# A change to a kernel

A Trainium2 kernel in raw Bass. Each change is traced through the code before it is run; then its result is given, and at the end why.

## The inputs

From the reference program:

~~~python
D_MODEL = 1024
BATCH = 1
SEQ = 2048
DEPTH = 1
DEC_BATCH = 8
DEC_SEQ = 8
PAST_LEN = 4096
PAGE_SIZE = 128
SSM_WIDTH = D_MODEL // 2
SSM_GROUP = 16
N_SSM_GROUPS = SSM_WIDTH // SSM_GROUP
SSM_STATE = 64
ATTN_WIDTH = D_MODEL - SSM_WIDTH
HEAD_DIM = 64
N_HEADS = ATTN_WIDTH // HEAD_DIM
N_KV_HEADS = 2
GQA = N_HEADS // N_KV_HEADS
KV_WIDTH = N_KV_HEADS * HEAD_DIM
IN_WIDTH = SSM_WIDTH + ATTN_WIDTH + 2 * KV_WIDTH
WINDOW = 128
BLOCK = 128
NUM_BUCKETS = 32
MAX_DISTANCE = 128
N_EXPERT_GROUPS = 4
EXPERTS_PER_GROUP = 4
N_EXPERTS = N_EXPERT_GROUPS * EXPERTS_PER_GROUP
TOP_K = 2
D_EXPERT = 256
N_MOD = 6
EPS = 1e-6
NEG_INF = -1e30
kernel_name = "hymba_s5_swa_sink_hmoe_decode_step"
~~~

The reference program's inputs, by name, type and shape:

~~~text
x_prompt: float32 [1, 2048, 1024]
x_sample: float32 [8, 8, 1024]
cache_k: float32 [1, 8, 128, 2, 64]
cache_v: float32 [1, 8, 128, 2, 64]
state_ssm_re: float32 [1, 8, 32, 64]
state_ssm_im: float32 [1, 8, 32, 64]
c_prompt: float32 [1, 1024]
c_sample: float32 [8, 1024]
rel_bias_table: float32 [32, 8]
w_ada: float32 [1, 1024, 6144]
b_ada: float32 [1, 6144]
g_pre_mix: float32 [1, 1024]
g_post_mix: float32 [1, 1024]
g_pre_ffn: float32 [1, 1024]
g_post_ffn: float32 [1, 1024]
w_in: float32 [1, 1024, 1280]
ssm_lam_re: float32 [1, 32, 64]
ssm_lam_im: float32 [1, 32, 64]
ssm_log_dt: float32 [1, 32]
ssm_b_re: float32 [1, 32, 64, 16]
ssm_b_im: float32 [1, 32, 64, 16]
ssm_c_re: float32 [1, 32, 16, 64]
ssm_c_im: float32 [1, 32, 16, 64]
ssm_d: float32 [1, 512]
w_glu: float32 [1, 512, 512]
b_glu: float32 [1, 512]
attn_sinks: float32 [1, 8]
g_ssm_out: float32 [1, 512]
g_attn_out: float32 [1, 512]
w_out: float32 [1, 1024, 1024]
w_group_router: float32 [1, 1024, 4]
b_group_router: float32 [1, 4]
w_expert_router: float32 [1, 1024, 4, 4]
b_expert_router: float32 [1, 4, 4]
w_exp_gate: float32 [1, 16, 1024, 256]
w_exp_up: float32 [1, 16, 1024, 256]
w_exp_down: float32 [1, 16, 256, 1024]
~~~

## The kernel

This version passes the check below. Parts that the changes do not touch are left out, as marked.

~~~python
import math
from contextlib import ExitStack
import numpy as np
import concourse.bass as bass
from concourse import mybir
F32 = mybir.dt.float32
F32R = mybir.dt.float32r
BF16 = mybir.dt.bfloat16
I32 = mybir.dt.int32
U32 = mybir.dt.uint32
ALU = mybir.AluOpType
ACT = mybir.ActivationFunctionType
AX = mybir.AxisListType
P = 128
D = 1024
# ... lines 16 to 20 left out
NT = NPT + 1
# ... lines 22 to 27 left out
NG, GC, NST = 32, 16, 64
L = 8
NCH = SEQ // L
WIN = 128
NBUCKET = 32
NH, NKV, GQ = 8, 2, 4
NE, EPG, NEG_ = 16, 4, 4
DE = 256
EPS = 1e-6
MASKED = -1e30
class Semaphores:
# ... lines 39 to 42 left out
    def get(self, name):
        self.held.append(self.nc.alloc_semaphore(name=name))
# ... lines 45 to 62 left out
    def sem(self, name):
        return self.top.get(f"{self.tag}_{name}")
# ... lines 65 to 68 left out
        self.area, self.at = area, at
        own = lambda name, a, shape: nc.alloc_sbuf_tensor_at(f"route_{name}", shape, F32, offset=at + a * D * 4)
        self.wgu, self.wd, self.o = own("wgu", 0, [P, 12 * D]), own("wd", 12, [P, 6 * D]), own("o", 18, [P, 2, D])
# ... lines 72 to 78 left out
        self.rc, self.before = (s.stack.enter_context(s.nc.sbuf_tensor(f"route_{n}", [P, w], F32, side="right")) for n, w in (("rc", RCW), ("before", P)))
# ... lines 80 to 87 left out
        self.eng, self.sem, self.base, self.n = eng, sem, 0, 0
# ... lines 89 to 95 left out
def three_products(nc, out, hi, lo, w_hi, w_lo, first, final):
    nc.tensor.matmul(out, hi, w_hi, start=first, stop=False)
    nc.tensor.matmul(out, hi, w_lo, start=False, stop=False)
    return nc.tensor.matmul(out, lo, w_hi, start=False, stop=final)
# ... lines 100 to 124 left out
def front(nc, T, top, cT):
    with Stage(nc, top, "fr") as s:
# ... lines 127 to 131 left out
        hi, lo = (hl[:, :, n, :].rearrange("p b (k n) -> p b k n", k=KD) for n in range(2))
# ... lines 133 to 150 left out
        st = s.sb("st", [P, 4, 4])
# ... lines 152 to 175 left out
        stored = [s.sem("st_even"), s.sem("st_odd")]
# ... lines 177 to 276 left out
        def _(pool):
# ... lines 278 to 284 left out
            for h in range(2):
                at = 64 + 32 * h
# ... lines 287 to 324 left out
        def _(act):
# ... lines 326 to 356 left out
            def out(t):
                act.wait_ge(rstd_ready, t + 2 if t else 1)
                if t:
                    act.wait_ge(stored[(t + 1) % 2], (t + 1) // 2 * 16)
                for c, (c0, n) in enumerate(cols):
                    act.wait_ge(mm_done, t * 3 + c + 1)
                    A(proj[:, (t + 1) % 2, c0:c0 + n], ps_m[:, c, 0:n], ACT.Copy, scale=st[:, (t + 1 if t else 0) % 4, 3:4]).then_inc(out_a, 1)
# ... lines 364 to 383 left out
            def split(k):
                act.wait_ge(w_in[k], 16)
                A(whi[:, k, :], raw[k], ACT.Copy, scale=gcol[:, k:k + 1]).then_inc(rounded, 1)
# ... lines 387 to 537 left out
        def _(dve):
# ... lines 539 to 666 left out
            def power_tables():
                up, down = slice(0, NST), slice(NST, P)
# ... lines 669 to 825 left out
        self.loaded, self.masked, self.widened, self.done, self.moved = (s.sem(n) for n in ("tab_loaded", "masked", "widened", "bias_done", "bias_moved"))
# ... lines 827 to 902 left out
def s5(nc, T, top, cT, first, proj_stored):
    with Stage(nc, top, "s5") as s:
# ... lines 905 to 911 left out
        A, B = s.sb("A", [P, 2, NCH + DB]), s.sb("B", [P, 2, NCH])
# ... lines 913 to 923 left out
        turned, added, g_ready, a_ready, b_ready, h_ready = (s.sem(n) for n in ("turned", "added", "g_ready", "a_ready", "b_ready", "h_ready"))
# ... lines 925 to 1012 left out
            def out(g):
                act.wait_ge(y_done, g + 1)
                if g >= 2:
                    act.wait_ge(y_flipped, g - 1)
                C(yT[:, g % 2, :], ps_v[:, 0:NCH + DB], ACT.Copy).then_inc(yT_ready, 1)
# ... lines 1018 to 1126 left out
        def _(dve):
# ... lines 1128 to 1139 left out
            def scan(g):
# ... lines 1141 to 1150 left out
                vec.tensor_copy(ss[:, :, g:g + 1], ps_s[:, par, NCH:NCH + DB].unsqueeze(2)).then_inc(turned, 1)
                dve.wait_ge(turned, g * 3 + 3)
# ... lines 1153 to 1159 left out
                vec.tensor_tensor(A[:, par, 1:NCH], G[:, par, 0:NCH - 1], cos[:, 0:NCH - 1], ALU.mult).then_inc(a_ready, 1)
# ... lines 1161 to 1176 left out
            dve.wait_ge(turned, 3 * NG)
# ... lines 1178 to 1185 left out
RG = 32
PIECES = 4
class MixingWeights:
    def __init__(self, held, plan):
# ... lines 1190 to 1193 left out
        at = -(-held.nc.sbuf_base // 32) * 32
        area = sb("area", [P, 2 * (2 + KD), D], F32R)
        plan.place(held.nc, area, at)
        self.hi, self.lo = area[:, 0:2 + KD, :], area[:, 2 + KD:, :]
# ... lines 1198 to 1204 left out
        self.y, self.at, self.z2 = sb("y", [P, 2, SW]), sb("at", [P, 2, AW]), sb("z2", [P, 2, SW])
# ... lines 1206 to 1221 left out
    def split(self, nc, pool, T, first, early):
        first.results.all_stored(pool)
        nc.gpsimd.memset(self.w_rt[:, :, NR:], 0.0).then_inc(self.padded, 1)
        for r in range(3):
            load_sample_mod(pool, T, self.mod[:, 1, r, :], 2 + r, self.smods)
        self.load_raw(pool, T, 0)
        self.load_raw(pool, T, 1)
        early.clear()
        for k in range(2 + KD):
            pool.wait_ge(self.odd if k % 2 else self.even, (k // 2 + 1) * 16)
            nc.gpsimd.tensor_copy(self.hi[:, k, :], self.raw[:, k % 2, :]).then_inc(self.rounded, 1)
            pool.wait_ge(self.rounded, k + 1)
            for n in range(PIECES):
                c = slice(n * D // PIECES, (n + 1) * D // PIECES)
                last = nc.gpsimd.tensor_tensor(self.lo[:, k, c], self.raw[:, k % 2, c], self.hi[:, k, c].bitcast(F32), ALU.subtract)
            last.then_inc(self.rest, 1)
            pool.wait_ge(self.rest, k + 1)
            if k < KD:
                self.load_raw(pool, T, k + 2)
        self.load(pool, T)
        pool.wait_ge(self.smods, 3 * 2 * DB * 16)
        pool.wait_ge(self.rows_in, 10 * 16)
        pool.wait_ge(self.padded, 1)
# ... lines 1245 to 1257 left out
def attention(nc, T, top, mw, first, early, staging):
# ... lines 1259 to 1261 left out
    with Stage(nc, top, "at") as s:
# ... lines 1263 to 1268 left out
        nm, ds = s.sb("nm", [P, 2, NH]), s.sb("ds", [P, 2, NH])
# ... lines 1270 to 1277 left out
        ps_s, ps_q, ps_t, ps_o = s.ps("ps_s", [P, 4, 512]), s.ps("ps_q", [P, 512]), s.ps("ps_t", [P, 2, 512]), s.ps("ps_o", [P, 512])
        (in_even, in_odd, sunk, q_flipped, k_flipped, q_moved, k_moved, summed, o_moved, scored, biased, shifted, exped, es_ready, turned, pt_a, pt_v,
         attended, den, rden, o_out, st_even, st_odd) = (s.sem(n) for n in (
# ... lines 1281 to 1294 left out
        def _(sp):
# ... lines 1296 to 1325 left out
            for p in range(LASTP + 1):
# ... lines 1327 to 1329 left out
                if p == PRE_LOAD:
# ... lines 1331 to 1335 left out
                    for t in range(2):
                        sp.dma_start(mw.y[:, t, :], T["y"][t * P:(t + 1) * P, :]).then_inc(pre_in, 16)
                        sp.dma_start(mw.at[:, t, :], T["attn"][t * P:(t + 1) * P, :]).then_inc(pre_in, 16)
# ... lines 1339 to 1345 left out
        def _(act):
            A = nc.scalar.activation
            def queries(p):
# ... lines 1349 to 1355 left out
                else:
                    A(qT[:, ORDER[p] % 2, :, :].rearrange("p g n -> p (g n)"), ps_q[:, :], ACT.Copy, scale=-HD ** -0.5).then_inc(q_moved, 1)
            def sums(p):
                if ORDER[p] != "S":
                    act.wait_ge(summed, DONE[p])
                    A(oT[:, :], ps_o[:, :], ACT.Copy).then_inc(o_moved, 1)
            def exps(p, half, kv):
# ... lines 1363 to 1372 left out
                if half and kv:
                    act.wait_ge(shifted, p + 1)
                    A(es[:, p % 2, :], ds[:, p % 2, :], ACT.Exp).then_inc(es_ready, 1)
            def probs(p, half):
                act.wait_ge(turned, 2 * p + half + 1)
                if ORDER[p] == "S":
                    n = 2 * half
                    A(s_pn[:, n, :], ps_t[0:DT, 0, P:2 * P], ACT.Copy)
                    A(s_pc[:, n, :], ps_t[:, 0, 0:P], ACT.Copy).then_inc(pt_a, 1)
                else:
                    b0, h = blocks_of(ORDER[p])[0], HEADS[half][0]
                    A(pT[:, b0:, h:h + 2, :], ps_t[:, 0, :].rearrange("p (h k n) -> p k h n", h=2, k=2)[:, b0:, :, :], ACT.Copy).then_inc(pt_a, 1)
# ... lines 1385 to 1416 left out
        def _(dve):
# ... lines 1418 to 1425 left out
            def minima(p, half):
# ... lines 1427 to 1437 left out
                else:
                    k0 = WIN * blocks_of(ORDER[p])[0]
                    dve.wait_ge(sunk, 1)
                    for h in HEADS[half]:
                        at = h % 2 * 2 * WIN
# ... lines 1443 to 1445 left out
                if half:
                    n, from_ = (NB, s_sink) if ORDER[p] == "S" else (NH, sink)
                    dve.wait_ge(biased, 2 * p + 2)
                    vec.tensor_tensor(ds[:, p % 2, 0:n], from_[:, :], nm[:, p % 2, 0:n], ALU.add).then_inc(shifted, 1)
            def probs(p, half):
                dve.wait_ge(turned, 2 * p + half + 1)
# ... lines 1452 to 1464 left out
            def out(p):
                dve.wait_ge(rden, p + 1)
                dve.wait_ge(attended, p + 1)
                if ORDER[p] == "S":
                    for half, bank in enumerate((ps_o, ps_q)):
                        c = slice(half * NKV, (half + 1) * NKV)
                        last = vec.tensor_tensor(s_o[:, c, :, :].rearrange("p k b d -> p k (b d)"), bank[:, :].rearrange("p (k m) -> p k m", k=NKV),
                                                 rd[:, p % 2, c].unsqueeze(2).broadcast_to([P, NKV, 4 * HD]), ALU.mult)
                    last.then_inc(o_out, 1)
                else:
                    t = ORDER[p]
                    if t >= 2:
                        dve.wait_ge(tile_out[t % 2], t // 2 * 16)
                    vec.tensor_tensor(o[:, t % 2, :].rearrange("p (k g d) -> p k g d", k=NKV, g=GQ), ps_o[:, :].rearrange("p (g k d) -> p k g d", g=GQ, k=NKV),
                                      rd[:, p % 2, :].rearrange("p (k g) -> p k g", k=NKV).unsqueeze(3).broadcast_to([P, NKV, GQ, HD]), ALU.mult).then_inc(o_out, 1)
# ... lines 1480 to 1512 left out
        def _(pe):
# ... lines 1514 to 1544 left out
            def scores(p, half):
# ... lines 1546 to 1556 left out
                else:
                    t = ORDER[p]
                    k0 = WIN * blocks_of(t)[0]
                    for g in range(2):
                        for kv in range(NKV):
                            rows, h = slice(kv * HD, (kv + 1) * HD), kv * GQ + 2 * half + g
                            at = g * 2 * WIN
# ... lines 1564 to 1566 left out
            def turn(p, half):
# ... lines 1568 to 1577 left out
                else:
                    for n, h in enumerate(HEADS[half]):
                        for k in blocks_of(ORDER[p]):
                            at = (n % 2 * 2 + k) * P
                            last = nc.tensor.transpose(ps_t[:, n // 2, at:at + P], sc[:, p % 2, h, k * WIN:(k + 1) * WIN], ident[:, :])
                last.then_inc(turned, 1)
# ... lines 1584 to 1639 left out
def mixing(nc, T, top, m, lg, plan, ident):
    with Stage(nc, top, "mx") as s:
        w_rt, b_glu, g_s, g_a, mod = m.w_rt, m.b_glu, m.g_s, m.g_a, m.mod
        y, at, x = m.y, m.at, s.sb("x", [P, 2, D])
# ... lines 1644 to 1651 left out
        st = s.sb("st", [P, 2, 12])
# ... lines 1653 to 1657 left out
        S = {n: s.sem(n) for n in names}
# ... lines 1659 to 1665 left out
            def sem(self, name):
                return S[f"{name}_{'odd' if self.par else 'even'}"]
# ... lines 1668 to 1682 left out
        def _(sp):
            def load_ya(u):
                sp.wait_ge(S["hc_ready"], u.t - 1)
                if u.last:
                    sp.wait_ge(S["spread"], 2 * NH * 16)
                    for h in range(2):
                        rows = slice(h * NS, (h + 1) * NS)
                        sp.dma_start(y[rows, u.par, :], T["y"][SEQ:SEQ + NS, :]).then_inc(u.sem("in"), 16)
                        sp.dma_start(at[rows, u.par, :], T["attn"][SEQ:SEQ + NS, :]).then_inc(u.sem("in"), 16)
                else:
                    sp.dma_start(y[:, u.par, :].unsqueeze(1), yv[:, bass.ds(u.t, 1), :]).then_inc(u.sem("in"), 16)
                    sp.dma_start(at[:, u.par, :].unsqueeze(1), av[:, bass.ds(u.t, 1), :]).then_inc(u.sem("in"), 16)
            def load_x(u):
# ... lines 1696 to 1699 left out
                else:
                    sp.dma_start(x[:, u.par, :].unsqueeze(1), xp[:, bass.ds(u.t, 1), :]).then_inc(u.sem("x"), 16)
            def clear(t):
                sp.dma_start(accv[:, bass.ds(t, 1), :], zeros).then_inc(S["zeroed"], 16)
            def store(u):
                sp.wait_ge(S["hn_ready"], u.t + 1)
                sp.dma_start(x2v[:, bass.ds(u.t, 1), :], x[:, u.par, :].unsqueeze(1)).then_inc(u.sem("stx"), 16)
                sp.dma_start(hnv[:, bass.ds(u.t, 1), :], hn[:, u.par, :].unsqueeze(1)).then_inc(u.sem("sth"), 16)
# ... lines 1708 to 1743 left out
        def _(pool):
            nc.gpsimd.memset(half[:, :], -0.5).then_inc(S["halved"], 1)
            pool.wait_ge(S["halved"], 1)
            def power(u, src, col, n, scales, part, ready):
# ... lines 1748 to 1754 left out
                nc.gpsimd.tensor_tensor(a[:, col + n:col + 2 * n], a[:, col:col + n], half[:, 0:n], ALU.pow).then_inc(S[ready], 1)
# ... lines 1756 to 1769 left out
        def _(act):
# ... lines 1771 to 1777 left out
            def square_attn(u):
                A(j4[:, :], at[:, u.par, :], ACT.Square, accum_out=st[:, u.par, 5:6]).then_inc(S["ss5"], 1)
            def glu(u, following=None):
# ... lines 1781 to 1785 left out
                A(j3[:, :], o4[:, :], ACT.Square, accum_out=st[:, u.par, 4:5]).then_inc(S["ss34"], 1)
            def square_mix(u):
                act.wait_ge(S["mix_done"], u.t + 1)
                A(j1[:, :], ps_m[:, u.par, :], ACT.Square, accum_out=st[:, u.par, 0:1]).then_inc(S["ss1"], 1)
            def square_x2(u):
                act.wait_ge(S["x2_ready"], u.t + 1)
                A(j2[:, :], x[:, u.par, :], ACT.Square, accum_out=st[:, u.par, 2:3]).then_inc(S["ss2"], 1)
            def move(u, dst, flipped, moved):
                act.wait_ge(S[flipped], u.t + 1)
                A(dst[:, 0:4, :], ps_t[:, 0, :].rearrange("p (k n) -> p k n", k=4), ACT.Copy).then_inc(S[moved], 1)
            def round_z(u, hi=zT[:, :, :]):
                act.wait_ge(S["z_flipped"], u.t + 1)
                A(hi, ps_z[:, :].rearrange("p (k n) -> p k n", k=4), ACT.Copy).then_inc(S["z_hi"], 1)
            def parts(u):
                act.wait_ge(S["routed"], u.t + 1)
                A(lT[:, :], ps_g[:, 0:P], ACT.Copy).then_inc(S["part_moved"], 1)
            def round_h(u):
                act.wait_ge(S["h_flipped"], u.t + 1)
                for h in range(2):
                    A(hT[:, 4 * h:4 * h + 4, :], ps_t[:, h, :].rearrange("p (k n) -> p k n", k=4), ACT.Copy).then_inc(S["h_moved_a"], 1)
# ... lines 1806 to 1841 left out
            A(hnT[:, 0:4, :], ps_t[:, 0, :].rearrange("p (k n) -> p k n", k=4), ACT.Copy).then_inc(S["n_moved_a"], 1)
            parts(Tile(0, LAST))
        @blk.vector
        def _(dve):
# ... lines 1846 to 1854 left out
            def move_z(u, hi=zT[:, :, :], lo=z_lo[:, :, :]):
                dve.wait_ge(S["z_hi"], u.t + 1)
                vec.tensor_tensor(lo, ps_z[:, :].rearrange("p (k n) -> p k n", k=4), hi.bitcast(F32), ALU.subtract).then_inc(S["z_moved"], 1)
            def move_h(u):
                for h in range(2):
                    part = slice(4 * h, 4 * h + 4)
                    dve.wait_ge(S["h_moved_a"], u.t * 2 + h + 1)
                    vec.tensor_tensor(h_lo[:, part, :], ps_t[:, h, :].rearrange("p (k n) -> p k n", k=4), hT[:, part, :].bitcast(F32),
                                      ALU.subtract).then_inc(S["h_moved_v"], 1)
# ... lines 1864 to 1870 left out
            def norms(u):
                dve.wait_ge(S["r34"], u.t + 1)
                vec.scalar_tensor_tensor(hc[:, u.par, 0:SW], o4[:, :], st[:, u.par, 6:7], g_s[:, :], ALU.mult, ALU.mult)
                vec.scalar_tensor_tensor(hc[:, u.par, SW:], at[:, u.par, :], st[:, u.par, 7:8], g_a[:, :], ALU.mult, ALU.mult).then_inc(S["hc_ready"], 1)
            def residual(u):
                kind = 1 if u.last else 0
                dve.wait_ge(S["r1"], u.t + 1)
                vec.scalar_tensor_tensor(tmp[:, :], ps_m[:, u.par, :], st[:, u.par, 1:2], mod[:, kind, 0, :], ALU.mult, ALU.mult).then_inc(S["mix_used"], 1)
# ... lines 1879 to 1881 left out
            def modulated(u):
# ... lines 1883 to 1885 left out
                vec.scalar_tensor_tensor(hn[:, u.par, :], x[:, u.par, :], st[:, u.par, 3:4], mod[:, kind, 1, :], ALU.mult, ALU.mult).then_inc(S["hn_part"], 1)
                dve.wait_ge(S["hn_part"], u.t + 1)
                vec.tensor_tensor(hn[:, u.par, :], hn[:, u.par, :], mod[:, kind, 2, :], ALU.add).then_inc(S["hn_ready"], 1)
            def modulated_halves(u):
# ... lines 1890 to 1892 left out
                for h in range(2):
                    c = slice(h * 512, (h + 1) * 512)
                    vec.scalar_tensor_tensor(hn[:, u.par, c], x[:, u.par, c], st[:, u.par, 3:4], mod[:, kind, 1, c], ALU.mult, ALU.mult).then_inc(S["hn_part"], 1)
# ... lines 1896 to 1900 left out
            def logits(u):
                dve.wait_ge(S["folded"], u.t + 1)
                vec.tensor_tensor(lg[:, bass.ds(u.t, 1), :], ps_g[:, P:P + NR].unsqueeze(1), m.b_rt[:, :].unsqueeze(1), ALU.add).then_inc(S["lg_used"], 1)
# ... lines 1904 to 1946 left out
        def _(pe):
# ... lines 1948 to 1958 left out
            def glu(u, routed=None, meanwhile=None, hi=zT[:, :, :], lo=z_lo[:, :, :]):
# ... lines 1960 to 1963 left out
                for k in range(4):
                    if meanwhile and k == 1:
                        flip_z(meanwhile)
                    last = three_products(nc, ps_g[:, :], hi[:, k, :], lo[:, k, :], m.glu_hi[:, k, :], m.glu_lo[:, k, :], k == 0, k == 3)
# ... lines 1968 to 1971 left out
            def mix(u, c):
# ... lines 1973 to 1975 left out
                at_ = slice(c * 512, (c + 1) * 512)
                for k in range(KD):
                    last = three_products(nc, ps_m[:, u.par, at_], hT[:, k, :], h_lo[:, k, :], m.out_hi[:, k, at_], m.out_lo[:, k, at_],
# ... lines 1979 to 1986 left out
            def route(u):
# ... lines 1988 to 1990 left out
                for k in range(KD):
                    at = k % 4 * RG
                    last = nc.tensor.matmul(ps_g[at:at + RG, 0:P], w_rt[:, k, :], hnT[:, k, :], start=(k < 4), stop=(k >= 4))
# ... lines 1994 to 2025 left out
                last.then_inc(S["n_flipped" if h else "n_first"], 1)
            fold(Tile(0, LAST - 1))
            route(Tile(0, LAST))
            fold(Tile(0, LAST))
# ... lines 2030 to 2035 stand in the diff
assert (NE - 3) % NSL == 1 and (NE - 2) % NSL == 2 and (NE - 1) % NSL == 0
LAG = 3
AHEAD = 2
PARTS = 4
# ... lines 2040 to 2057 left out
def moe(nc, T, top, lg, plan_in):
    E16 = [P, NT, NE]
    with Stage(nc, top, "ex") as s:
        rc, before = plan_in.rc, plan_in.before
        at_hi = -(-nc.sbuf_base // 32) * 32
        w_hi, x2_kept = s.sb("w_hi", [P, 2, KD * 2 * DE], F32R), s.sb("x2", [P, NKEPT, D])
        wd_hi = s.sb("wd_hi", [P, 2, D], F32R)
# ... lines 2065 to 2069 left out
        A = s.sb("A", E16, BF16)
# ... lines 2071 to 2078 left out
        wgu, wd = plan_in.wgu, plan_in.wd
        x, xT, x_lo = s.sb("x", [P, U, D + 4]), s.sb("xT", [P, KD, P], F32R), s.sb("x_lo", [P, KD, P], F32R)
# ... lines 2081 to 2083 left out
        wd_lo, a_hi, a_lo = (s.sb(n, [P, 2, k], F32R) for n, k in (("wd_lo", D), ("a_hi", P), ("a_lo", P)))
        at_lo = -(-nc.sbuf_base // 32) * 32
        w_lo = s.sb("w_lo", [P, 2, KD * 2 * DE], F32R)
# ... lines 2087 to 2090 left out
        o, free = plan_in.o, s.sb("free", [16, 4])
        o_all, TE = o[:, :, :].rearrange("p n d -> p (n d)"), NT * NE
        OH, prod = (o_all[:, n * 2 * TE:(n + 1) * 2 * TE].rearrange("p (k t e) -> p k t e", k=2, e=NE) for n in range(2))
        hits = [o_all[:, a:a + NT * NTILE // 2].bitcast(BF16).rearrange("p (t n) -> p t n", n=NTILE) for a in (6 * TE, 2 * TE)]
        sumt, slot = o_all[:, 4 * TE:5 * TE].rearrange("p (e t) -> p e t", t=NT), o_all[:, 5 * TE:6 * TE].rearrange("p (t e) -> p t e", e=NE)
# ... lines 2096 to 2110 stand in the diff
        half = lambda n: slice(0, NT) if n == 0 else slice(NT, 2 * NT)
        blk = s.block()
        for n in range(U):
            for name in ("gu", "d", "x"):
                S[name, n] = s.sem(f"{name}{n}")
        for e in range(NSL):
# ... lines 2117 to 2119 left out
        for t in range(NKEPT, NT):
            S["x2", t] = s.sem(f"x2_{t}")
        HT = NTILE // 2
# ... lines 2123 to 2126 left out
        rows_of = lambda t: slice(0, NS) if t == LAST else slice(0, P)
        sem = lambda name, par: S[f"{name}_{'odd' if par else 'even'}"]
        gv, uv = (T[n].rearrange("a e (k p) f -> p (a e) k f", p=P) for n in ("w_exp_gate", "w_exp_up"))
        dv = T["w_exp_down"].rearrange("a e (k p) n -> p (a e) k n", p=P)
        gu_slots = wgu[:, :].rearrange("p (s k f) -> p s k f", s=NSL, k=KD)
        d_slots = wd[:, :].rearrange("p (s k f) -> p s k f", s=NSL, k=2)
        @blk.sync
        def _(sp):
            row5 = T["w_ada"][0, :, 5 * D:6 * D].rearrange("(k p) n -> p k n", p=P)
            for n in range(NSL):
# ... lines 2137 to 2139 left out
            sp.dma_start(wd[:, :].rearrange("p (k n) -> p k n", n=D), row5[:, 0:6, :]).then_inc(S["w5_in"], 16)
            sp.dma_start(c5, T["cT"].rearrange("p (k n) -> p k n", k=KD)).then_inc(S["w5_in"], 16)
            plan_in.load_first(sp, T, range(NSL - 1, NSL))
# ... lines 2143 to 2145 left out
            for e in range(NSL):
# ... lines 2147 to 2152 left out
            def expert(t):
                e = sp.value_load(plan[0:1, 0, bass.ds(t, 1)], min_val=0, max_val=NE - 1)
                fresh = sp.value_load(plan[0:1, 1, bass.ds(t, 1)], min_val=0, max_val=1)
                return e, fresh, sp.value_load(plan[0:1, 2, bass.ds(t, 1)], min_val=0, max_val=NSL - 1)
            def gate_up_weights(t, n):
                e, fresh, slot = expert(t)
                sp.wait_ge(S["w_split"], t * PARTS + PARTS)
                for half, view in enumerate((gv, uv)):
                    sp.dma_start(gu_slots[:, bass.ds(slot, 1), :, half * DE:(half + 1) * DE], view[:, bass.ds(e, 1), :, :], cond=fresh).then_inc(S["gu", n], 16)
            def down_weights(t, n):
                e, fresh, slot = expert(t)
                sp.wait_ge(S["d_done"], t + 1)
                sp.dma_start(d_slots[:, bass.ds(slot, 1), :, :], dv[:, bass.ds(e, 1), :, :], cond=fresh).then_inc(S["d", n], 16)
            for t in range(U):
                if t + AHEAD >= NSL:
                    gate_up_weights(t + AHEAD, (t + AHEAD) % U)
                if t >= NSL:
                    down_weights(t, t)
            store_row5()
            sp.wait_ge(S["out5"], 4 * 16)
            sp.dma_start(x2_kept[:, :, :], T["x2"][0:NKEPT * P, :].rearrange("(n p) d -> p n d", p=P)).then_inc(S["x2_in"], 16)
            with sp.Fori(1, NTILE // U - 1) as i:
# ... lines 2175 to 2182 stand in the diff
                for t in tiles:
                    load_x2(t)
            def load_x2_flipped(tile, t):
                sp.wait_ge(S["x_flipped"], tile + 1)
                load_x2(t)
            for n in range(U):
                t = NTILE - U + n
                if t + AHEAD < NTILE:
                    gate_up_weights(t + AHEAD, (n + AHEAD) % U)
                down_weights(t, n)
# ... lines 2193 to 2201 stand in the diff
                R = rows_of(t)
                sp.dma_start(f_of(t)[R, :], T["acc"][t * P:t * P + R.stop, :]).then_inc(S["f", t], 16)
            sp.wait_ge(S["gu_done"], NTILE - 1)
            for t in range(13, NT):
                load_x2(t)
            sp.wait_ge(S["d_done"], NSL + NTILE)
            sp.dma_start(G2[:, 0, :], mod_row(T, 5)).then_inc(S["G2_in"], 16)
            sp.wait_ge(S["st_even"], (HT + 1) * 16)
            sp.wait_ge(S["st_odd"], (HT + 1) * 16)
# ... lines 2211 to 2217 left out
        def _(pool):
            pool.dma_start(free[0:16, 0:2], T["rconst"][0:16, 0:2]).then_inc(S["st_even"], 16)
            pool.dma_start(free[0:16, 2:4], T["rconst"][0:16, 2:4]).then_inc(S["st_odd"], 16)
            nc.gpsimd.memset(x2_kept[:, 0, 0:512], 0.0).then_inc(S["cleared5"], 1)
            pool.wait_ge(S["cleared5"], 1)
            for a in range(4):
                q = slice(a * 256, (a + 1) * 256)
# ... lines 2225 to 2236 left out
            def gather(t):
                pool.indirect_dma_start(x[:, t % U, :], None, T["hn2"], bass.IndirectOffsetOnAxis(rows[:, t:t + 1], 0)).then_inc(S["x", t % U], 16)
            def store(t):
                pool.wait_ge(S["o_out_a"], t * 2 + 4)
                if t:
                    pool.wait_ge(sem("st", (t - 1) % 2), ((t - 1) // 2 + 2) * 16)
                pool.indirect_dma_start(T["acc"], bass.IndirectOffsetOnAxis(to[:, t:t + 1], 0), o[:, t % 2, :], None, compute_op=ALU.add).then_inc(sem("st", t % 2), 16)
# ... lines 2244 to 2258 left out
            pool.wait_ge(S["st_even"], (HT + 1) * 16)
            pool.wait_ge(S["st_odd"], (HT + 1) * 16)
            for n, t in enumerate(BY_POOL):
                pool.wait_ge(S["x2", t], 16)
                pool.wait_ge(S["gained"], n + 1)
                nc.gpsimd.tensor_tensor(f_of(t), f_of(t), x2_of(t), ALU.add).then_inc(S["y_pool"], 1)
        @blk.scalar
        def _(act):
            act.sem_inc(S["o_out_a"], 2)
# ... lines 2268 to 2272 left out
            def move_x(t):
                act.wait_ge(S["x_flipped"], t + 1)
                for h in range(2):
                    A(xT[:, 4 * h:4 * h + 4, :], ps_t[:, h, :].rearrange("p (k n) -> p k n", k=4), ACT.Copy).then_inc(S["x_moved_a"], 1)
            def round_w(t, par, parts, slot):
                for c in parts:
                    A(w_hi[:, par, c * PW:(c + 1) * PW], wgu[:, bass.ds(slot * (KD * 2 * DE) + c * PW, PW)], ACT.Copy).then_inc(S["w_rounded"], 1)
            def weights_of(t, n, q):
                act.wait_ge(S["gu", n], q * 32 + 32)
                return act.value_load(plan[0:1, 2, bass.ds(t, 1)], min_val=0, max_val=NSL - 1)
            def gate(t, par):
                act.wait_ge(S["gu_done"], t + 1)
                A(th[:, :], ps_h[:, par, 0:DE], ACT.Tanh, scale=0.5).then_inc(S["th_ready"], 1)
# ... lines 2286 to 2295 stand in the diff
                act.wait_ge(S["d_done"], t + NSL + 1)
                act.wait_ge(sem("st", par), q * 16 + 16)
                for c in range(2):
                    A(o[:, par, c * 512:(c + 1) * 512], ps_o[:, c * 512:(c + 1) * 512], ACT.Copy).then_inc(S["o_out_a"], 1)
# ... lines 2300 to 2304 left out
            for n in range(2):
                act.wait_ge(S["hit"], n + 1)
                if n == 0:
                    for t in range(NT):
                        last = A(Tq[:, t, 1, :], hits[0][:, t, :], ACT.Copy, scale=float(t))
                    last.then_inc(S["tiled"], 1)
                A(Tq[:, half(n), 0, :], hits[n], ACT.Copy, scale=C["q"]).then_inc(S["numbered"], 1)
            move_x(0)
            act.wait_ge(S["planned"], 1)
            for e in range(1, NSL):
                act.wait_ge(S["first_gu", e], 32)
            round_w(1, 1, range(PARTS), weights_of(1, 1, 0))
            gate(0, 0)
            move_x(1)
            round_w(2, 0, range(PARTS), weights_of(2, 2, 0))
            for e in range(NSL):
                act.wait_ge(S["first_d", e], 16)
            round_d(0, 0, 0, 0)
            move_a(0)
            def step(t, k, i, more=True):
                par = k % 2
                gate(t, par)
                move_x(t + 1)
                if more:
                    slot = weights_of(t + 2, (k + 2) % U, i + (k + 2) // U)
                    round_w(t + 2, par, range(PARTS // 2), slot)
                out(t - 1, 1 - par, i * (U // 2) + (k - 1) // 2)
                move_a(t)
                round_d(t, k % U, i + k // U, slot_of(t))
                if more:
                    round_w(t + 2, par, range(PARTS // 2, PARTS), slot)
            with act.Fori(0, NTILE // U - 1) as i:
                for k in range(1, U + 1):
# ... lines 2338 to 2348 stand in the diff
            act.wait_ge(S["x_moved_v"], 2 * NTILE)
            act.wait_ge(S["G2_in"], 16)
            A(ps_gain, G2[:, 0, :], ACT.Copy).then_inc(S["gain_moved"], 1)
            def root(t):
                R = rows_of(t)
                act.wait_ge(S["f", t], 16)
                A(junk[R, :], f_of(t)[R, :], ACT.Square, accum_out=norm[R, t, 0:1]).then_inc(S["summed"], 1)
                act.wait_ge(S["summed"], t + 1)
                A(norm[R, t, 1:2], norm[R, t, 0:1], ACT.Sqrt, scale=1.0 / D, bias=eps[R, :]).then_inc(S["rooted"], 1)
            def store_y(t):
# ... lines 2359 to 2363 left out
                act.dma_start(dst, f_of(t)[rows_of(t), :]).then_inc(S["y_out"], 16)
# ... lines 2365 to 2371 left out
        def _(dve):
            vec = nc.vector
            dve.sem_inc(S["w_split"], NSL * PARTS)
# ... lines 2375 to 2393 left out
            vec.tensor_tensor(ex[:, :, :], gl, over4(mg), ALU.subtract).then_inc(S["de"], 1)
# ... lines 2395 to 2401 left out
            vec.tensor_tensor(e2, m2, m1, ALU.subtract).then_inc(S["de"], 1)
            dve.wait_ge(S["de"], 2)
            tt(eq[:, :, :], ohg[:, :, :], over4(C["valid"]), ALU.mult)
            for k, oh in enumerate((oh1, oh2)):
# ... lines 2406 to 2424 left out
            tt(begin[:, :], end[:, :], nt[:, :], ALU.subtract)
            ts(begin[:, :], begin[:, :], float(P), None, ALU.mult, ALU.bypass)
            tt(sumt[:, :, :], sumt[:, :, :], counts, ALU.subtract)
            tt(sumt[:, :, :], sumt[:, :, :], begin[:, :].unsqueeze(2).broadcast_to([P, NE, NT]), ALU.add)
            tt(slot[:, :, :], sumt[:, :, :].rearrange("p e t -> p t e"), ps_r.rearrange("p (t e) -> p t e", t=NT), ALU.add)
            tt(prod[:, :, :, :], OH[:, :, :, :], slot[:, :, :].unsqueeze(1).broadcast_to([P, 2, NT, NE]), ALU.mult)
# ... lines 2431 to 2445 left out
            def split_w(t, par, parts, slot):
                for c in parts:
                    dve.wait_ge(S["w_rounded"], t * PARTS + c + 1)
                    vec.tensor_tensor(w_lo[:, par, c * PW:(c + 1) * PW], wgu[:, bass.ds(slot * (KD * 2 * DE) + c * PW, PW)],
                                      w_hi[:, par, c * PW:(c + 1) * PW].bitcast(F32), ALU.subtract).then_inc(S["w_split"], 1)
            split_w(0, 0, range(1), 0)
            dve.wait_ge(S["turned"], 1)
# ... lines 2453 to 2464 left out
            chain.mark(vec.scalar_tensor_tensor(fresh, expert, NSL - 0.5, fresh, ALU.is_gt, ALU.mult))
            ts(slot_w, expert, 1.0 / NSL, 0.5 / NSL - 0.5, ALU.mult, ALU.add)
            ts(slot_w, slot_w, MAGIC_R, None, ALU.add, ALU.bypass)
            ts(slot_w, slot_w, -MAGIC_R, None, ALU.add, ALU.bypass)
            chain.then(vec.scalar_tensor_tensor(slot_w, slot_w, -float(NSL), expert, ALU.mult, ALU.add))
            vec.tensor_copy(plan[:, :, :], et[:, :, :]).then_inc(S["planned"], 1)
            dve.wait_ge(S["planned"], 1)
            def move_x(t):
                for h in range(2):
                    part = slice(4 * h, 4 * h + 4)
# ... lines 2475 to 2486 stand in the diff
            def gate(t, n):
                par = n % 2
                dve.wait_ge(S["th_ready"], t + 1)
                vec.scalar_tensor_tensor(sg[:, :], th[:, :], 1.0, ps_h[:, par, 0:DE], ALU.add, ALU.mult).then_inc(S["sg_ready"], 1)
                dve.wait_ge(S["sg_ready"], t + 1)
                dve.wait_ge(S["wt_ready"], t + 1)
                vec.scalar_tensor_tensor(a[:, :], sg[:, :], wt[:, n:n + 1], ps_h[:, par, DE:], ALU.mult, ALU.mult).then_inc(S["a_ready"], 1)
            move_x(0)
            dve.wait_ge(S["mm5"], 1)
            split_w(1, 1, range(PARTS), slot_of(1))
            dve.wait_ge(S["consts5"], 8 * 16)
            vec.tensor_tensor(bias5, ps_h[:, 1, 0:256], bias5, ALU.add).then_inc(S["mod5"], 1)
            dve.wait_ge(S["mod5"], 1)
            vec.tensor_tensor(bias5, bias5, gain5, ALU.mult).then_inc(S["row5"], 1)
# ... lines 2501 to 2506 stand in the diff
                own = slot_of(t)
                gate(t, k % U)
                move_x(t + 1)
# ... lines 2510 to 2515 stand in the diff
            with dve.Fori(0, NTILE // U - 1) as i:
                for k in range(1, U + 1):
# ... lines 2518 to 2525 stand in the diff
                vec.reciprocal(norm[R, t, 2:3], norm[R, t, 1:2]).then_inc(S["rstd"], 1)
                dve.wait_ge(S["rstd"], t + 1)
                gain = G2[R, 1, :] if t == LAST else ps_gain
                if t in BY_POOL:
                    vec.scalar_tensor_tensor(f_of(t), f_of(t), norm[R, t, 2:3], gain, ALU.mult, ALU.mult).then_inc(S["gained"], 1)
                    return
                vec.scalar_tensor_tensor(ps_f[R, :], f_of(t)[R, :], norm[R, t, 2:3], gain, ALU.mult, ALU.mult).then_inc(S["g_ready"], 1)
                dve.wait_ge(S["g_ready"], BY_DVE.index(t) + 1)
                if t >= NKEPT:
                    dve.wait_ge(S["x2", t], 16)
                vec.tensor_tensor(f_of(t)[R, :], ps_f[R, :], x2_of(t)[R, :], ALU.add).then_inc(S["y_ready"], 1)
# ... lines 2537 to 2543 left out
        def _(pe):
            pe.sem_inc(S["d_done"], NSL)
# ... lines 2546 to 2555 left out
            last.then_inc(S["turned"], 1)
# ... lines 2557 to 2568 left out
            def gate_up(t, n):
                pe.wait_ge(S["x_moved_v"], t * 2 + 2)
                pe.wait_ge(S["w_split"], (t + NSL + 1) * PARTS)
                for k in range(KD):
                    at = slice(k * 2 * DE, (k + 1) * 2 * DE)
                    last = three_products(nc, ps_h[:, n % 2, :], xT[:, k, :], x_lo[:, k, :], w_hi[:, n % 2, at], w_lo[:, n % 2, at], k == 0, k == KD - 1)
                last.then_inc(S["gu_done"], 1)
            def flip_a(t):
                pe.wait_ge(S["a_ready"], t + 1)
# ... lines 2578 to 2593 stand in the diff
                    flip_x(t0 + k + 1, (k + 1) % U, i + (k + 1) // U)
                    down(t0 + k - 1)
                    flip_a(t0 + k)
            pe.wait_ge(S["ident_in"], 16)
            flip_x(0, 0, 0, True)
            gate_up(0, 0)
            flip_x(1, 1, 0)
            flip_a(0)
            pe.wait_ge(S["mod5"], 1)
            with pe.Fori(0, NTILE // U - 1) as i:
# ... lines 2604 to 2613 stand in the diff
    swap[q, (q + NST) % P] = 1
    hsel = np.zeros((NH, NKV, P), np.float32)
    for r in range(P):
        for kv in range(NKV):
            hsel[kv * GQ + r // DT % GQ, kv, r] = 1
    return {"ident": np.eye(P, dtype=np.float32), "swap": swap, "sgn": np.where(q < NST, 1, -1).astype(np.float32)[:, None],
            "onehot": bucket_onehot(), "hsel": hsel, "before": (q[:, None] < q[None, :]).astype(np.float32), "rconst": routing_constants(), "zeros": np.zeros((P, D), np.float32)}
SCRATCH = {"mods": ((1 + DB, 6, D), F32), "cT": ((P, KD * 32), F32), "proj": ((TOK, INW), F32), "rec": ((NG, P, RECW), F32),
           "hpre": ((P, NG * DB), F32), "r8": ((P, NG), F32), "y": ((TOK, SW), F32), "bias_rows": ((P, RB), F32),
           "attn": ((TOK, AW), F32), "attn_s": ((P, 2 * NKV * HD), F32), "x2": ((TOK, D), F32), "hn2": ((TOK, D + 4), F32), "acc": ((TOK + P, D), F32)}
# ... lines 2624 to 2669 left out
~~~

## The check

Each version is built for the chip and then run in the instruction-level simulator with its race detector on. The run must end, and the outputs must be finite and agree with the reference within bounds. A version can fail by a data race, a semaphore race, a deadlock, NaN or inf, wrong values, a read of memory that it has not written, or a refusal by the build. The simulator fills memory that was never written with NaN and refuses most reads of bytes that still belong to an earlier tile.

## Change 1, to the kernel above

~~~diff
--- before.py
+++ after.py
@@ -2030,6 +2030,7 @@
 PAIRS = 2 * (SEQ + NS)
 NTILE = (PAIRS + NE * (P - 1)) // P
 NSLOT = NTILE * P
+LAST_TILE = NTILE - 1
 NSL = 3
 U = 4
 NKEPT = 1
@@ -2096,15 +2097,16 @@
         ps_t, ps_h, ps_a, ps_o = s.ps("ps_t", [P, 2, 512]), s.ps("ps_h", [P, 2, 512]), s.ps("ps_a", [P, 512]), s.ps("ps_o", [P, D])
         G2 = wd[:, 4 * D:6 * D].rearrange("p (n d) -> p n d", d=D)
         spare_hi, spare_lo = (nc.alloc_sbuf_tensor_at(f"ex_spare{n}", [P, 8, D], F32, offset=at) for n, at in enumerate((at_hi, at_lo)))
-        x2_of = lambda t: x2_kept[:, t, :] if t < 1 else wgu[:, (t + 3) * D:(t + 4) * D] if t < 9 else x[:, t - 9, 0:D] if t < 13 else spare_hi[:, t - 13, :]
+        x2_of = lambda t: x2_kept[:, t, :] if t < 1 else wgu[:, (t + 3) * D:(t + 4) * D] if t < 9 else x[:, t - 9, 0:D] if t < 13 else spare_hi[:, t - 11, :] if t < 15 else spare_lo[:, t - 13, :]
         w5 = lambda k: wd[:, k * D:(k + 1) * D] if k < 6 else w5_rest[:, k - 6, :]
         bias5, gain5, c5 = x2_kept[:, 0, 0:256], x2_kept[:, 0, 256:512], x2_kept[:, 0, 512:768].rearrange("p (k n) -> p k n", k=KD)
+        last_hi, last_lo = (b[:, (NTILE - 2) % 2, 0:2 * D].rearrange("p (k n) -> p k n", k=2) for b in (w_hi, w_lo))
         norm, eps = s.sb("norm", [P, NT, 3]), s.sb("eps", [P, 1])
-        f_of = lambda t: wgu[:, t * D:(t + 1) * D] if t < 4 else spare_hi[:, t, :] if t < 8 else spare_lo[:, t - 8, :] if t < 16 else wd[:, 2 * D:3 * D]
+        f_of = lambda t: wgu[:, t * D:(t + 1) * D] if t < 4 else spare_hi[:, t, :] if t < 8 else spare_hi[:, t - 8, :] if t < 10 else spare_lo[:, t - 10, :] if t < 12 else spare_lo[:, t - 8, :] if t < 16 else wd[:, 2 * D:3 * D]
         ps_gain, ps_f = (a[:, :, :].rearrange("p n d -> p (n d)") for a in (ps_t, ps_h))
         junk = wd[:, 3 * D:4 * D]
         names = ("x2_in G2_in G2_samples eps_set warm tailed hit tiled tiled_late numbered tail_out weighed wt_ready to_ready summed rooted rstd gained gain_moved y_pool g_ready y_ready y_out cleared5 consts5 w5_in mm5 mod5 row5 out5 ident_in step de exped hot counted planned matched turned rows_ready x_flipped x_moved_a x_moved_v w_rounded w_split d_rounded d_split a_split gu_done th_ready "
-                 "sg_ready a_ready a_flipped a_moved d_done o_out_a st_even st_odd").split()
+                 "sg_ready a_ready a_flipped a_moved d_first d_done o_out_a st_even st_odd").split()
         S = {n: s.sem(n) for n in names}
         ps_r, ps_c, ps_i = ps_o[:, 0:NT * NE], ps_o[:, 512:512 + NT * NE], ps_a[:, 0:2 * NTILE]
         C = {n: rc[:, a:a + w] for n, (a, w) in RC.items()}
@@ -2175,8 +2177,12 @@
                 for n in range(U):
                     gate_up_weights(i * U + n + AHEAD, (n + AHEAD) % U)
                     down_weights(i * U + n, n)
+            under_way = []
             def load_x2(t):
                 R = rows_of(t)
+                if len(under_way) >= 2:
+                    sp.wait_ge(S["x2", under_way[-2]], 16)
+                under_way.append(t)
                 sp.dma_start(x2_of(t)[R, :], T["x2"][t * P:t * P + R.stop, :]).then_inc(S["x2", t], 16)
             def load_x2_past(tile, tiles):
                 sp.wait_ge(S["w_split"], (tile + NSL + 1) * PARTS)
@@ -2193,9 +2199,8 @@
                 if n == 1:
                     load_x2_past(NTILE - 3, range(1, 5))
                     load_x2_flipped(NTILE - 4, 9)
-                if n == 2:
-                    load_x2_past(NTILE - 2, range(5, 9))
-                    load_x2_flipped(NTILE - 3, 10)
+            load_x2_past(NTILE - 2, range(5, 9))
+            load_x2_flipped(NTILE - 3, 10)
             load_x2_flipped(NTILE - 2, 11)
             load_x2_flipped(NTILE - 1, 12)
             def load_f(t):
@@ -2286,10 +2291,10 @@
             def move_a(t):
                 act.wait_ge(S["a_flipped"], t + 1)
                 A(a_hi[:, :, :], ps_a[:, 0:2 * P].rearrange("p (k n) -> p k n", k=2), ACT.Copy, scale=0.5).then_inc(S["a_moved"], 1)
-            def round_d(t, n, q, slot):
+            def round_d(t, n, q, slot, hi=wd_hi):
                 act.wait_ge(S["d", n], q * 16 + 16)
                 for k in range(2):
-                    A(wd_hi[:, k, :], wd[:, bass.ds(slot * (2 * D) + k * D, D)], ACT.Copy).then_inc(S["d_rounded"], 1)
+                    A(hi[:, k, :], wd[:, bass.ds(slot * (2 * D) + k * D, D)], ACT.Copy).then_inc(S["d_rounded"], 1)
             def slot_of(t):
                 return act.value_load(plan[0:1, 2, bass.ds(t, 1)], min_val=0, max_val=NSL - 1)
             def out(t, par, q):
@@ -2338,11 +2343,14 @@
                     step(i * U + k, k, i)
             for k in range(1, U - 1):
                 step(NTILE - U + k, k, NTILE // U - 1, k == 1)
-            gate(NTILE - 1, 1)
+            round_d(LAST_TILE, U - 1, NTILE // U - 1, slot_of(LAST_TILE), last_hi)
+            gate(LAST_TILE, 1)
+            move_a(LAST_TILE)
             out(NTILE - 2, 0, HT - 1)
-            move_a(NTILE - 1)
-            round_d(NTILE - 1, U - 1, NTILE // U - 1, slot_of(NTILE - 1))
-            out(NTILE - 1, 1, HT - 1)
+            act.wait_ge(sem("st", 1), (HT - 1) * 16 + 16)
+            for c, done in enumerate(((S["d_first"], 1), (S["d_done"], LAST_TILE + NSL + 1))):
+                act.wait_ge(*done)
+                A(o[:, 1, c * 512:(c + 1) * 512], ps_o[:, c * 512:(c + 1) * 512], ACT.Copy).then_inc(S["o_out_a"], 1)
             act.wait_ge(S["eps_set"], 1)
             A(norm[:, 0, 1:2], eps[:, :], ACT.Sqrt).then_inc(S["warm"], 1)
             act.wait_ge(S["warm"], 1)
@@ -2475,12 +2483,13 @@
                     dve.wait_ge(S["x_moved_a"], t * 2 + h + 1)
                     vec.tensor_tensor(x_lo[:, part, :], ps_t[:, h, :].rearrange("p (k n) -> p k n", k=4), xT[:, part, :].bitcast(F32),
                                       ALU.subtract).then_inc(S["x_moved_v"], 1)
-            def split_d(t, slot):
+            def split_a(t):
                 dve.wait_ge(S["a_moved"], t + 1)
                 vec.scalar_tensor_tensor(a_lo[:, :, :], ps_a[:, 0:2 * P].rearrange("p (k n) -> p k n", k=2), 0.5, a_hi[:, :, :].bitcast(F32), ALU.mult, ALU.subtract).then_inc(S["a_split"], 1)
+            def split_d(t, slot, hi=wd_hi, lo=wd_lo):
                 for k in range(2):
                     dve.wait_ge(S["d_rounded"], t * 2 + k + 1)
-                    vec.tensor_tensor(wd_lo[:, k, :], wd[:, bass.ds(slot * (2 * D) + k * D, D)], wd_hi[:, k, :].bitcast(F32), ALU.subtract).then_inc(S["d_split"], 1)
+                    vec.tensor_tensor(lo[:, k, :], wd[:, bass.ds(slot * (2 * D) + k * D, D)], hi[:, k, :].bitcast(F32), ALU.subtract).then_inc(S["d_split"], 1)
             def slot_of(t):
                 return dve.value_load(plan[0:1, 2, bass.ds(t, 1)], min_val=0, max_val=NSL - 1)
             split_w(0, 0, range(1, PARTS), 0)
@@ -2501,6 +2510,7 @@
             gate(0, 0)
             move_x(1)
             split_w(2, 0, range(PARTS), slot_of(2))
+            split_a(0)
             split_d(0, slot_of(0))
             def step(t, k, i, more=True):
                 par = k % 2
@@ -2510,6 +2520,7 @@
                 if more:
                     slot = slot_of(t + 2)
                     split_w(t + 2, par, range(PARTS // 2), slot)
+                split_a(t)
                 split_d(t, own)
                 if more:
                     split_w(t + 2, par, range(PARTS // 2, PARTS), slot)
@@ -2518,8 +2529,9 @@
                     step(i * U + k, k, i)
             for k in range(1, U - 1):
                 step(NTILE - U + k, k, NTILE // U - 1, k == 1)
-            gate(NTILE - 1, U - 1)
-            split_d(NTILE - 1, slot_of(NTILE - 1))
+            split_d(LAST_TILE, slot_of(LAST_TILE), last_hi, last_lo)
+            gate(LAST_TILE, U - 1)
+            split_a(LAST_TILE)
             def finish(t):
                 R = rows_of(t)
                 dve.wait_ge(S["rooted"], t + 1)
@@ -2578,16 +2590,20 @@
                 for k in range(2):
                     last = nc.tensor.transpose(ps_a[:, k * P:(k + 1) * P], a[:, k * P:(k + 1) * P], ident[:, :])
                 last.then_inc(S["a_flipped"], 1)
-            def down(t):
+            def down_half(t, c, hi=wd_hi, lo=wd_lo):
+                at = slice(c * 512, (c + 1) * 512)
+                pe.wait_ge(S["o_out_a"], t * 2 + c + 1)
+                for k in range(2):
+                    last = three_products(nc, ps_o[:, at], a_hi[:, k, :], a_lo[:, k, :], hi[:, k, at], lo[:, k, at], k == 0, k == 1)
+                return last
+            def ready(t):
                 pe.wait_ge(S["a_moved"], t + 1)
                 pe.wait_ge(S["a_split"], t + 1)
                 pe.wait_ge(S["d_split"], t * 2 + 2)
-                for c in range(2):
-                    at = slice(c * 512, (c + 1) * 512)
-                    pe.wait_ge(S["o_out_a"], t * 2 + c + 1)
-                    for k in range(2):
-                        last = three_products(nc, ps_o[:, at], a_hi[:, k, :], a_lo[:, k, :], wd_hi[:, k, at], wd_lo[:, k, at], k == 0, k == 1)
-                last.then_inc(S["d_done"], 1)
+            def down(t):
+                ready(t)
+                down_half(t, 0)
+                down_half(t, 1).then_inc(S["d_done"], 1)
             def steps(t0, i, n):
                 for k in range(1, n + 1):
                     gate_up(t0 + k, k % U)
@@ -2604,10 +2620,14 @@
                 steps(i * U, i, U)
             last_i = NTILE // U - 1
             steps(NTILE - U, last_i, U - 2)
-            gate_up(NTILE - 1, U - 1)
-            down(NTILE - 2)
-            flip_a(NTILE - 1)
-            down(NTILE - 1)
+            gate_up(LAST_TILE, U - 1)
+            ready(NTILE - 2)
+            down_half(NTILE - 2, 0)
+            flip_a(LAST_TILE)
+            down_half(NTILE - 2, 1).then_inc(S["d_done"], 1)
+            ready(LAST_TILE)
+            down_half(LAST_TILE, 0, last_hi, last_lo).then_inc(S["d_first"], 1)
+            down_half(LAST_TILE, 1, last_hi, last_lo).then_inc(S["d_done"], 1)
 def constants():
     q = np.arange(P)
     swap = np.zeros((P, P), np.float32)
~~~

### Trace

1. Diff in order.
 - `LAST_TILE`: a name for NTILE - 1.
 - `x2_of`, `f_of`: tiles 8 to 16 are placed elsewhere in `spare_hi`/`spare_lo`. `last_hi`/`last_lo` are new views of `w_hi`/`w_lo`, and `d_first` is a new semaphore.
 - SP: `load_x2` gets a throttle through `under_way`, and the `n == 2` x2 loads move behind the loop.
 - ACT: `round_d` takes a destination. In the tail, `round_d` and `move_a` of the last tile come before `out(NTILE - 2)`, and the last `out` is split per bank of `ps_o`.
 - DVE: `split_a` is cut out of `split_d`, and the tail is reordered.
 - PE: `down` is cut into `ready` and `down_half`. In the tail, `flip_a(LAST_TILE)` stands between the two halves of tile 46.

2. Numbers. PAIRS = 2 * 2112 = 4224 and 4224 + 2032 = 6256, so NTILE = 48, LAST_TILE = 47 and HT = 24. `w_hi` is [P, 2, 4096], which is 8 rows of D. `spare_hi` covers it exactly: rows 0-3 are parity 0, rows 4-7 parity 1. `last_hi` uses parity (48 - 2) % 2 = 0, columns 0:2048, which are rows 0 and 1. `last_lo` is the same in `w_lo`.

3. Do the new placements collide? `spare_hi`: f 8, 9 in rows 0, 1; x2 13, 14 in rows 2, 3; f 4-7 in rows 4-7. `spare_lo`: f 10, 11 in rows 0, 1; x2 15, 16 in rows 2, 3; f 12-15 in rows 4-7. They are disjoint. x2 13-16 load after `sp.wait_ge(S["gu_done"], NTILE - 1)`, so gate_up(46), the last reader of parity 0 weights, has finished. Rows 2 and 3 are not `last_hi`/`last_lo`. The printed wait `d_done >= NSL + NTILE` = 51 covers tile 47 for what follows it on SP. The calls of `load_f` stand in omitted lines.

4. SP throttle. `sp.wait_ge(S["x2", under_way[-2]], 16)` names only tiles 1 to 16, and `for t in range(NKEPT, NT)` creates those semaphores. Each wait is for a DMA that SP has already issued, so no cycle arises. `down_weights(47, 3)` now waits only for `d_done >= 48` before the x2 loads of tiles 5-8. Those still wait for `w_split >= 200`, which is tile 46 split (12 + 4 * 47 = 200). This closes.

5. May ACT write `last_hi` early? `step(46, ...)` runs `gate(46, 0)`, which waits for `gu_done >= 47`. PE has then read parity 0 for tile 46, and PE had waited for DVE's `w_split`. `round_d(47, ...)` follows in ACT's order and waits for `S["d", 3] >= 192`. DVE's `last_lo` write waits for `d_rounded` 95 and 96, behind its own `th_ready` 47. PE reads both behind `ready(47)`: `d_split >= 96`. The views are written before they are read, and the order holds.

6. Can the new tail deadlock? ACT: round_d(47), gate(47), move_a(47), out(46), last out. DVE: split_d(47), gate(47), split_a(47). PE: gate_up(47), ready(46), half 0 of 46, flip_a(47), half 1 of 46, ready(47), the halves of 47. flip_a(47) needs `a_ready` 48 from DVE gate(47), which needs `th_ready` 48 from ACT gate(47), which needs `gu_done` 48 from gate_up(47). ACT's move_a(47) needs `a_flipped` 48. out(46) needs `d_done` 50, from half 1 of 46. Half 0 of 47 needs `o_out_a >= 95`, the first copy of out(46), and half 1 needs 96. Everything is reachable.

7. PSUM. `down_half(47, 0)` writes bank 0 of `ps_o` while ACT may copy bank 1 of tile 46. The Trainium skill's PSUM page forbids two engines only on one bank and quadrant, and these are different banks. flip_a(47) writes `ps_a` after `ready(46)` has waited for `a_moved` 47 and `a_split` 47, so both readers of tile 46 in `ps_a` are done. The last copies wait for `d_first >= 1` and `d_done >= 51`, each raised by one engine in order.

8. What did the removed order protect? Formerly ACT ran `out(NTILE - 2, ...)` and then `move_a(NTILE - 1)`. `out(46)` holds `act.wait_ge(S["d_done"], t + NSL + 1)`, that is 50, so PE had finished down(46) before ACT rewrote `a_hi`. Now `move_a(LAST_TILE)` stands first. Its only own wait is `act.wait_ge(S["a_flipped"], t + 1)`, that is 48. Does `a_flipped` 48 cover all readers of tile 46's `a_hi`?

9. PE's order: `down_half(NTILE - 2, 0)`, `flip_a(LAST_TILE)`, `down_half(NTILE - 2, 1)`. `last.then_inc(S["a_flipped"], 1)` fires when the second transpose completes, before half 1 of tile 46 has run. Half 1 computes `three_products(nc, ps_o[:, at], a_hi[:, k, :], a_lo[:, k, :], ...)` for k = 0 and 1, so it reads the whole of `a_hi` and `a_lo`.

10. Is `a_hi` double-buffered? Its shape is [P, 2, P], and `move_a` writes `a_hi[:, :, :]` from both transposed chunks of `ps_a`. The axis of 2 is the contraction chunk k, so there is one buffer. Tile 47's move overwrites the very bytes that half 1 of tile 46 reads.

11. Does another wait order them? Half 1 waits for `o_out_a >= 46 * 2 + 2` = 94. `o_out_a` starts at 2 and is 94 after out(45), which ACT issued before move_a(46). That orders nothing against move_a(47). gate(47) waits for `gu_done` 48, which precedes half 0 of 46. The `d_done` 50 wait comes after the move. Nothing orders ACT's write against PE's reads.

12. The same holds for `a_lo`: DVE's `split_a(47)` waits for `a_moved` 48 and then writes `a_lo`, with half 1 of 46 possibly still reading it. In the loop's steady state move_a(t) still follows out(t - 1), so only the tail is exposed.

13. Forecast: placements, semaphore counts and PSUM banks close, and no cycle appears. The fault is the unordered rewrite of `a_hi` (and `a_lo`) for tile 47 against half 1 of tile 46. It lacks an ordering path on every schedule, so the race detector should report it before any value is compared. Wrong values would be only a consequence.

Verdict before the run: it fails with a data race (chance of passing: 4 in 100).

### Result

The version failed with a data race.

~~~text
RaceCondition: Single-core race (core 0)
WRITE(ex_a_hi) without proper synchronization with prior op READ(ex_a_hi) which is PE instruction #6334, but this WRITE is only synchronized with PE instructions through #6332.
Prior Instruction I-13484 :  PE Matmult out=[dt.float32@ex_ps_o_set+512:[[1024, 128], [1, 512]]] in=[dt.float32r@ex_wd_lo_set+512:[[2048, 128], [1, 512]], dt.float32r@ex_a_hi_set:[[256, 128], [1, 128]]] start_tensor_calc=False stop_tensor_calc=False tile_size=(128, 128) tile_position=(0, 0) 
Current Instruction I-11838 : ACT Activation wait:S[ex_a_flipped]>=48 out=[dt.float32r@ex_a_hi_set:[[256, 128], [1, 256]]] in=[dt.float32@ex_ps_a_set:[[512, 128], [1, 256]], 0, 0.5, 0] func=ActivationFunctionType.Copy  update:S[ex_a_moved]++1
~~~

## Trying a fix

Steps 8 to 12 found this. The WRITE is I-11838, ACT's `move_a(LAST_TILE)` behind `ex_a_flipped` >= 48; the READ is PE #6334, half 1 of tile 46, while the write is synchronized only through #6332. ACT must wait for `d_done` 50; `a_moved` 48 then orders `a_lo` too.

~~~diff
--- before.py
+++ after.py
@@ -2346,4 +2346,5 @@
             round_d(LAST_TILE, U - 1, NTILE // U - 1, slot_of(LAST_TILE), last_hi)
             gate(LAST_TILE, 1)
+            act.wait_ge(S["d_done"], LAST_TILE + NSL)
             move_a(LAST_TILE)
             out(NTILE - 2, 0, HT - 1)
~~~

`d_done` starts at 3 and reaches 50 when half 1 of tile 46 completes. That half needs only `o_out_a` 94, from `out(45)`, so the new wait closes no cycle; increment 51 needs `a_moved` 48 and follows it. `split_a(LAST_TILE)` inherits the order. The early transpose, separate last weights and split last copies remain. The main risk is a second fault that this race hid, perhaps in an omitted `load_f` call or in the moved x2 loads. Chance of passing: 88 in 100.

The patched version passed the check.

The patch passed the check (it was not run on a chip) and cures the race: the added wait puts half 1 of tile 46 ahead of ACT's rewrite of `a_hi`, and `a_moved` 48 carries that to `a_lo`. It gives up the overlap of `move_a(LAST_TILE)` with that half. "needs only `o_out_a` 94" is false: half 1 also stands behind `ready(46)` and `flip_a(LAST_TILE)`, so `a_ready` 48; none needs the patched move.

## Why change 1 failed

The rule, stated by the message, is that a write must be synchronized with another engine's earlier reads of its bytes. In the kernel before change 1 `out` came first, with its `d_done` >= 50.

The values on a chip could be wrong: the Trainium skill's architecture page calls unsynchronized access by independent engines a real hazard, and half 1 could multiply tile 47's activations. That is not run.

The trace in hindsight. One detail of step 1 is false: not all of tiles 8 to 16 are placed elsewhere. Only `f_of` of tiles 8 to 11 and `x2_of` of tiles 13 to 16 move; `f_of` of tiles 12 to 15 keeps rows 4 to 7 of `spare_lo`, as step 3 lists, so tile 12 does not move at all. Steps 8 to 11 decided the case.

Recounted: NTILE 48, `w_split` 200, `S["d", 3]` 192, `d_rounded` 95 and 96, `d_done` 50 and 51. The message confirms the `a_hi` pair. The `a_lo` pair of step 12 is not in the message, but follows from the same lines. No run tested that pair alone. The passing run reported nothing against the placements of step 3, which the patched version keeps, nor against the order of step 6, to which it adds one wait. Step 3 left the calls of `load_f` to omitted lines.

To carry over. When a change moves a producer ahead of the wait that also protected a single buffer's previous readers, or puts a signalling instruction between two halves of a consumer, check that what still orders the producer's write covers the last read of that buffer.
